# A change to a kernel

A Trainium2 kernel in Tile for eight cores. Each change is traced through the code before it is run; then its result is given, and at the end why.

## The inputs

From the reference program:

~~~python
D_MODEL = 1024
BATCH = 1
SEQ = 1024
DEPTH = 2
EPS = 1e-6
ROPE_THETA = 10000.0
MASK_VALUE = -1e30
DN_HEADS = 4
DN_DK = 128
DN_DV = 128
DN_CONV = 4
DN_CHUNK = 64
SC_CHANNELS = 512
SC_CONV = 3
HG_HEADS = 4
HG_DK = 128
HG_DV = 128
HG_CHUNK = 64
SWA_PATTERNS = ((128, 1), (512, 4), (2048, 16))
SWA_HEADS = 4
SWA_DH = 128
FFN_HIDDEN = -(-8 * D_MODEL // (3 * 256)) * 256
DN_W = DN_HEADS * DN_DK
DN_VW = DN_HEADS * DN_DV
AB_SPLITS = (2 * DN_W + DN_VW, DN_VW, DN_HEADS, DN_HEADS, SC_CHANNELS, SC_CHANNELS, SC_CHANNELS)
AB_IN = sum(AB_SPLITS)
AB_OUT = DN_VW + SC_CHANNELS
HG_W = HG_HEADS * HG_DK
HG_VW = HG_HEADS * HG_DV
SWA_W = len(SWA_PATTERNS) * SWA_HEADS * SWA_DH
CD_SPLITS = (HG_W, HG_W, HG_VW, HG_VW, SWA_W, SWA_W, SWA_W)
CD_IN = sum(CD_SPLITS)
CD_OUT = HG_VW + SWA_HEADS * SWA_DH
N_EVEN = (DEPTH + 1) // 2
N_ODD = DEPTH // 2
kernel_name = 'hybrid_deltanet_shortconv_hgrn2_dilated_swa'
_drawn_inputs = setup_float32
def setup_float32(seed: int = 0) -> dict:
    key = jax.random.key(0)
    keys = iter(jax.random.split(key, 24))
    f32 = jnp.float32
    def dense(shape, fan_in):
        return jax.random.normal(next(keys), shape, f32) * (fan_in ** -0.5)
    def gain(shape):
        return 1.0 + 0.02 * jax.random.normal(next(keys), shape, f32)
    x = jax.random.normal(next(keys), (BATCH, SEQ, D_MODEL), f32)
    norm_mix_g = gain((DEPTH, D_MODEL))
    norm_ffn_g = gain((DEPTH, D_MODEL))
    norm_final_g = gain((D_MODEL,))
    ab_w_in = dense((N_EVEN, D_MODEL, AB_IN), D_MODEL)
    dn_conv_w = dense((N_EVEN, DN_CONV, 2 * DN_W + DN_VW), DN_CONV)
    dn_a_log = jnp.log(jax.random.uniform(next(keys), (N_EVEN, DN_HEADS), f32, 1.0, 16.0))
    dt = jnp.exp(jax.random.uniform(next(keys), (N_EVEN, DN_HEADS), f32, math.log(1e-3), math.log(1e-1)))
    dn_dt_bias = dt + jnp.log(-jnp.expm1(-dt))
    dn_norm_g = gain((N_EVEN, DN_DV))
    sc_conv_w = dense((N_EVEN, SC_CONV, SC_CHANNELS), SC_CONV)
    ab_w_out = dense((N_EVEN, AB_OUT, D_MODEL), AB_OUT)
    cd_w_in = dense((N_ODD, D_MODEL, CD_IN), D_MODEL)
    hg_lower_bounds = 0.1 * jax.random.normal(next(keys), (N_ODD, HG_W), f32)
    hg_norm_g = gain((N_ODD, HG_DV))
    cd_w_out = dense((N_ODD, CD_OUT, D_MODEL), CD_OUT)
    ffn_w_gate = dense((DEPTH, D_MODEL, FFN_HIDDEN), D_MODEL)
    ffn_w_up = dense((DEPTH, D_MODEL, FFN_HIDDEN), D_MODEL)
    ffn_w_down = dense((DEPTH, FFN_HIDDEN, D_MODEL), FFN_HIDDEN)
    return {'x': x, 'norm_mix_g': norm_mix_g, 'norm_ffn_g': norm_ffn_g, 'norm_final_g': norm_final_g,
            'ab_w_in': ab_w_in, 'dn_conv_w': dn_conv_w, 'dn_a_log': dn_a_log, 'dn_dt_bias': dn_dt_bias,
            'dn_norm_g': dn_norm_g, 'sc_conv_w': sc_conv_w, 'ab_w_out': ab_w_out,
            'cd_w_in': cd_w_in, 'hg_lower_bounds': hg_lower_bounds, 'hg_norm_g': hg_norm_g,
            'cd_w_out': cd_w_out, 'ffn_w_gate': ffn_w_gate, 'ffn_w_up': ffn_w_up, 'ffn_w_down': ffn_w_down}
def setup_float32(seed=0):
    import zlib
    import numpy as np
    out = dict(_drawn_inputs(seed))
    spreads = {}
    factors = {'norm_ffn_g': 3.262, 'norm_final_g': 2.998, 'dn_norm_g': 7.178, 'hg_norm_g': 8.0}
    for name, (base, spread) in spreads.items():
        noise = np.random.default_rng([zlib.crc32(name.encode()), seed]).standard_normal(out[name].shape)
        drawn = base * np.exp(spread * noise) if base else spread * noise
        out[name] = jnp.asarray(drawn.astype(out[name].dtype))
    for name, factor in factors.items():
        out[name] = (out[name] * factor).astype(out[name].dtype)
    return out
def setup_inputs():
    return {k: jnp.asarray(v).astype(jnp.bfloat16) for k, v in setup_float32(0).items()}
~~~

## The kernel

This version passes the check below. Parts that the changes do not touch are left out, as marked.

~~~python
import math
import numpy as np
import ml_dtypes
from concourse import mybir
import concourse.bass as bass
from concourse.kernels.custom_comms.mesh import tile_mesh_allgather_device, tile_mesh_alltoall_device
F32, BF = mybir.dt.float32, mybir.dt.bfloat16
ACT = mybir.ActivationFunctionType
ALU = mybir.AluOpType
AX = mybir.AxisListType
G = [list(range(8))]
NEG = -1e30
bf16 = ml_dtypes.bfloat16
DBG = None
NRING = 11
# ... lines 16 to 18 left out
def _consts():
    i = np.arange(128)
    s, t = i[:, None], i[None, :]
    ident = (s == t).astype(np.float32)
    upper = (s <= t).astype(np.float32)
    maskneg = np.where(s <= t, 0.0, NEG).astype(np.float32)
    swap = (s == (t + 64) % 128).astype(np.float32)
# ... lines 26 to 37 left out
    for par in (0, 1):
# ... lines 39 to 49 left out
    sin = np.where(i[:, None] < 64, -np.sin(ang), np.sin(ang))
# ... lines 51 to 53 left out
    msk = c(np.stack([np.concatenate([m, m1, m2], axis=1) for m in m0]))
    rope = c(np.concatenate([cos, sin], axis=1))
# ... lines 56 to 58 left out
def kernel(tc, ins, outs):
    nc = tc.nc
    out = outs[0]
    PE, V, S, P = nc.tensor, nc.vector, nc.scalar, nc.gpsimd
    pid = nc.partition_id()
    head = pid // 2
    half = pid % 2
    ca = pid // 4
    cst_d, cstf_d, msk_d, rope_d, ropep_d, flag_d = [
        nc.inline_tensor(a, name="ct%d" % i) for i, a in enumerate(_consts())
    ]
    def dump(t):
        n = 1
        for d in t.shape[1:]:
            n *= d
        eng = nc.gpsimd if t.dtype != BF else nc.sync
        names = "abcd"[: len(t.shape) - 1]
        if len(names) > 1:
            t = t.rearrange("p %s -> p (%s)" % (" ".join(names), " ".join(names)))
        nn = min(n, 8192)
        eng.dma_start(out=out[0].rearrange("(p x) d -> p (x d)", p=128)[:, 0:nn], in_=t[:, 0:nn])
    from contextlib import ExitStack
    with ExitStack() as es:
        cp = es.enter_context(tc.sbuf_pool(name="const", bufs=1))
        ring = es.enter_context(tc.sbuf_pool(name="ring", bufs=NRING))
        hp = es.enter_context(tc.sbuf_pool(name="hp", bufs=1))
        sp = es.enter_context(tc.sbuf_pool(name="sp", bufs=2))
        pp = es.enter_context(tc.psum_pool(name="pp", bufs=8))
        def ps(shape, dt=F32):
            return pp.tile(shape, dt, name="ps", tag="ps")
        def mm(o, l, r, start=True, stop=True, **kw):
            return PE.matmul(o, lhsT=l, rhs=r, start=start, stop=stop, **kw)
        seg = {"set": None, "acts": []}
        NOSYNC = mybir.DependencyInfo(mybir.DependencyClass.NoSync, mybir.DependencyReason.DATA)
        def actset(name):
            i = S.preload_act_table_set(name).ins
# ... lines 95 to 97 left out
        def A(*a, **kw):
            r = S.activation(*a, **kw).ins
            if seg["set"] is not None:
                tc.add_manual_dep(r, seg["set"].name, NOSYNC, reason="table segment")
# ... lines 102 to 111 stand in the diff
        def load_w(slots, wsrc, i, c0):
            nc.sync.dma_start(out=slots[i // 4][:, :, i % 4, :], in_=wsrc[:, :, bass.ds(head * 128 + c0, 128)])
        def win_slots(n):
            return [ring.tile([128, 8, 4, 128], BF, name="rw%d" % i, tag="r") for i in range((n + 3) // 4)]
        def load_win(name, col0s):
            wsrc = ins[name][0].rearrange("(k p) c -> p k c", p=128)
            slots = win_slots(len(col0s))
# ... lines 119 to 129 stand in the diff
        load_x(0)
        nc.sync.dma_start(out=xhal[:], in_=ins["x"][0][508:512, :])
        g_bc = gload(ins["norm_mix_g"][0:1, :], nc.sync)
        load_x(1)
        cst = cp.tile([128, 128 * 10 + 192], BF, name="cst")
        nc.sync.dma_start(out=cst[:], in_=cst_d[:, :])
        ident = cst[:, 0:128]
        swap = cst[:, 128:256]
        ones = cst[:, 256:384]
        lev = [cst[:, 384 + 128 * i : 512 + 128 * i] for i in range(7)]
        hmask = cst[:, 1280:1472]
# ... lines 141 to 144 left out
        KB, QB, VB, ZB, SIB, GCB, GBB = range(7)
# ... lines 146 to 169 left out
        wout = load_wout("ab_w_out")
        g_ffn = gload(ins["norm_ffn_g"][0:1, :], nc.sync)
        eps = cp.tile([128, 6], F32, name="eps")
        cvals = [1.0, 0.0, 1e-6, math.log(128.0 ** -0.5), 4e-6, math.log(0.5)]
        for i, v in enumerate(cvals):
            V.memset(eps[:, i : i + 1], v)
        onec, zeroc, epsc, lnqc, eps4c, lnhc = [eps[:, i : i + 1] for i in range(6)]
        cols = cp.tile([128, 17], F32, name="cols")
        pt = ps([128, 17], BF)
        PE.transpose(pt[:], rows[:], ident[0:17, 0:17])
        V.tensor_copy(cols[:], pt[:])
        diag = cp.tile([128, 15, 128], BF, name="diag")
        for i in range(15):
            P.tensor_scalar(diag[:, i, :], ident, cols[:, i : i + 1], None, ALU.mult)
        nega = cp.tile([128, 2], F32, name="nega")
# ... lines 185 to 191 stand in the diff
            res = []
# ... lines 193 to 198 stand in the diff
                dt_ = ring.tile([128, 4, 1024], BF, name="rd", tag="r")
                nc.sync.dma_start(out=dt_[:, 0 : w // 128, :], in_=ds_[:, i * 4 : i * 4 + w // 128, :])
                res.append((gt, ut, dt_, w))
            return res
        def sumsq(h, junk, n=128):
            st = sp.tile([128, 4], F32, name="st", tag="st", bufs=4)
            A(junk, h, ACT.Square, bias=zeroc[0:n], accum_out=st[0:n, 0:1])
            return st
        def rstd_of(h, junk, n=128):
            st = sumsq(h, junk, n)
            A(st[0:n, 1:2], st[0:n, 0:1], ACT.Ln, bias=epsc[0:n], scale=1.0 / 1024)
            A(st[0:n, 2:3], st[0:n, 1:2], ACT.Exp, bias=zeroc[0:n], scale=-0.5)
            return st[0:n, 2:3]
        def rms(h, g, dst, n=128):
            r = rstd_of(h, dst, n)
            V.scalar_tensor_tensor(dst, h, r, g[0:n], ALU.mult, ALU.mult)
        def transpose_to(hn, dst_of, n=128):
            p_ = ps([128, 8, n], BF)
            for k in range(8):
                PE.transpose(p_[:, k, :], hn[0:n, k * 128 : k * 128 + 128], ident[0:n, 0:n])
            V.tensor_copy(dst_of(0, 4), p_[:, 0:4, :])
            S.copy(dst_of(4, 8), p_[:, 4:8, :])
        def norm_T(h, g):
            hn = sp.tile([128, 1024], BF, name="hn", tag="hn")
# ... lines 223 to 226 left out
        def scaled_T(h, g):
            hn = sp.tile([128, 1024], BF, name="hn", tag="hn")
            hT = sp.tile([128, 8, 128], BF, name="hT", tag="hT", bufs=1)
            junk = sp.tile([128, 1024], BF, name="hj", tag="hn")
# ... lines 231 to 235 left out
            for n in range(2):
                cs = slice(n * 512, n * 512 + 512)
                V.tensor_tensor(hn[:, cs], h[:, cs], g[:, cs], ALU.mult)
                p_ = ps([128, 4, 128], BF)
# ... lines 240 to 246 left out
        def allgather(srcs, pool):
            dst = [pool.tile([128, 8, x.shape[1]], BF, name="ev%d" % j) for j, x in enumerate(srcs)]
            with tc.collective(replica_groups=G, shared_outs=[d[:] for d in dst], sems=len(srcs)) as cc:
                incs = [cc.remote_dma_broadcast_einops(d[:], x, remote_sem=sm_, repeat="R p f -> S p R f")
                        for d, x, sm_ in zip(dst, srcs, cc.sems)]
                for d, inc, sm_ in zip(dst, incs, cc.sems):
                    cc.wait_inc(sm_, inc, acquire=[d[:]])
            return dst
        def out_proj(lhs, h):
            hn_ = hp.tile([128, 1024], F32, name="h", tag="h", bufs=2)
            for n in range(2):
                p_ = ps([128, 512])
# ... lines 259 to 262 left out
        def sigmoid(dst, x, neg=-1.0):
            e = sp.tile([128, 512], F32, name="sge", tag="sge", bufs=2)
            n = dst.shape[-1]
            A(e[:, 0:n], x, ACT.Exp, bias=zeroc, scale=neg)
            A(e[:, 0:n], e[:, 0:n], ACT.Ln, bias=onec)
            A(dst, e[:, 0:n], ACT.Exp, bias=zeroc, scale=-1.0)
        def rsqrt(dst, src, e, scale=1.0, lnmul=None):
# ... lines 270 to 272 left out
        def ffn(h, hTr, ws):
            hT, rh, rr = hTr
            with tc.sbuf_pool(name="ffn", bufs=2) as fp:
                d0, d1 = ps([128, 512]), ps([128, 512])
                def up(i):
                    gt, ut, dt_, w = ws[i]
                    pg, pu = ps([128, 512]), ps([128, 512])
# ... lines 280 to 290 left out
                def down(i, hd):
                    gt, ut, dt_, w = ws[i]
                    nb = w // 128
# ... lines 294 to 299 left out
                def down2(i, ht):
                    dt_, w = ws[i][2:]
                    nb = w // 128
# ... lines 303 to 306 left out
                with tc.manual_schedule(engines={mybir.EngineType.PE}):
                    hds = [up(0)]
                    for i in range(1, 6):
                        hds.append(up(i))
# ... lines 311 to 313 left out
                V.tensor_tensor(hn_[:, 0:512], d0[:], h[:, 0:512], ALU.add)
                V.tensor_tensor(hn_[:, 512:1024], d1[:], h[:, 512:1024], ALU.add)
            return hn_
        def state_exchange(sbf, pool):
            ev = pool.tile([128, 8, 128], BF, name="sev", tag="sev", bufs=1)
            tile_mesh_allgather_device(tc, ev[:], sbf, "R p f -> S p R f", replica_groups=G)
            sin = pool.tile([128, 128], BF, name="sin", tag="sin", bufs=1)
            V.tensor_scalar(sin[:], ev[:, bass.ds(head * 2, 1), :].rearrange("p a f -> p (a f)"), flag[:, 0:1], None, ALU.mult)
            return sin
# ... lines 323 to 328 stand in the diff
            rsqrt(rs[:], pss[:], e, 1.0 / 128)
            og = pool.tile([128, 512], F32, name="og", tag="og", bufs=1)
            V.tensor_tensor(og[:], psO[:], gate[:], ALU.mult)
            r = "p (b t) -> p b t"
            V.tensor_tensor(dst, og[:].rearrange(r, b=4), rs[:].rearrange(r, b=4), ALU.mult)
        ring0 = load_ffn(0)
# ... lines 335 to 349 stand in the diff
            V.tensor_copy(wsel[:, :, 0:1], w8[:, :, bass.ds(head, 1)])
            V.tensor_copy(wsel[:, :, 1:2], w8[:, :, bass.ds(head + 4, 1)])
            pab = ps([128, 4, 2])
            for c in range(4):
                for k in range(8):
                    mm(pab[:, c, :], hTh[:, k, c * 128 : c * 128 + 128], wsel[:, k, :],
# ... lines 356 to 358 left out
            V.tensor_scalar(axx, pab[:, :, 1], nega[:, 1:2], None, ALU.add)
            A(aab, axx, ACT.Abs, bias=zeroc)
            A(e1, aab, ACT.Exp, bias=zeroc, scale=-1.0)
            A(l1, e1, ACT.Ln, bias=onec)
            A(bx, pab[:, :, 0], ACT.Exp, bias=zeroc, scale=-1.0)
            V.tensor_scalar(bx, bx, 1.0, None, ALU.add)
# ... lines 365 to 371 stand in the diff
            hal = ap.tile([128, 5, 4], BF, name="hal")
            def proj_steps(i, box):
                if i in (KB, QB, VB, SIB, GCB):
                    hi = (KB, QB, VB, SIB, GCB).index(i)
                    phal = ps([128, 4])
                    for k in range(8):
                        mm(phal[:], wab(i, k), hThal[:, k, :], start=k == 0, stop=k == 7)
                    V.tensor_scalar(hal[:, hi, :], phal[:], flag[:, 0:1], None, ALU.mult)
                box.append(ps([128, 512]))
                for k in range(8):
                    mm(box[0][:], wab(i, k), own(k), start=k == 0, stop=k == 7)
                    yield
# ... lines 384 to 393 left out
            def conv(i, p_):
# ... lines 395 to 401 left out
                dst = ap.tile([128, 512], BF, name="s%d" % i)
# ... lines 403 to 414 left out
            pq = proj(QB)
            conv(KB, pk)
            pv = proj(VB)
# ... lines 418 to 425 left out
            conv(VB, pv)
# ... lines 427 to 430 left out
            A(egc, gc[:], ACT.Exp, bias=zeroc)
            V.scalar_tensor_tensor(kbc, beta, -1.0, egc, ALU.mult, ALU.mult)
            V.tensor_tensor(kdc, pgr[:, :, 127], gc[:], ALU.subtract)
            A(kdc, kdc, ACT.Exp, bias=zeroc)
# ... lines 435 to 441 stand in the diff
                A(DT[:, c, :], gm[:, c, :], ACT.Exp, bias=ngc[:, c : c + 1])
            bDT = ap.tile([128, 4, 128], BF, name="bDT")
            V.tensor_tensor(bDT[:], pbr[:].rearrange("p (a b) -> p a b", a=4), DT[:], ALU.mult)
            def filler():
                b1 = []
                yield from proj_steps(SIB, b1)
                si = ap.tile([128, 512], BF, name="si")
                S.copy(si[:], b1[0][:])
                b2 = []
                yield from proj_steps(GCB, b2)
# ... lines 452 to 467 left out
            zg = ap.tile([128, 512], BF, name="zg")
            mix = ap.tile([128, 8, 256], BF, name="mix")
# ... lines 470 to 477 left out
            ptk = ps([128, 4, 2, 128], BF)
# ... lines 479 to 518 left out
            for i in range(1, 7):
# ... lines 520 to 531 left out
                for g in range(2):
                    X, XT, nW = Xs[g], XTs[g], nWs[g]
# ... lines 534 to 549 left out
            X = Xf
# ... lines 551 to 555 left out
            ZT = ap.tile([128, 4, 128], BF, name="ZT")
# ... lines 557 to 580 left out
            psO = ps([128, 512])
            pz_ = ps([128, 4, 128])
            for c in range(4):
# ... lines 584 to 591 left out
                V.scalar_tensor_tensor(SPb2[:], SPf[:], gtot[:, c : c + 1], pS[:], ALU.mult, ALU.add)
                if c < 3:
                    V.scalar_tensor_tensor(SPf2[:], SPf[:], gtot[:, c : c + 1], pS[:], ALU.mult, ALU.add)
                fill(2)
                SPf, SPb = SPf2, SPb2
            S.copy(ZT[:], pz_[:])
            sin = state_exchange(SPb[:, 0, :], ap)
            mm(psO[:], sin[:], ZT[:].rearrange("p a b -> p (a b)"), start=False, stop=True)
            fill(100)
            if DBG == "oT":
# ... lines 602 to 608 stand in the diff
            tile_mesh_alltoall_device(tc, mixr[:], mix[:], "R p S f -> S p R f", replica_groups=G)
        def lhs_ab(kt):
            ty, hh = kt // 4, kt % 4
            return mixr[:, bass.ds(ca + 2 * hh, 1), ty * 128 : ty * 128 + 128].rearrange("p a t -> p (a t)")
        h1 = out_proj(lhs_ab, h0)
        hTr = scaled_T(h1, g_ffn)
# ... lines 615 to 789 stand in the diff
                for c in range(4):
# ... lines 791 to 808 stand in the diff
                nb1 = min(b + 1, 3)
                nb2 = b + 1
                specs = [
                    (0, nb0, ks[0][:, t0 * 128 : (2 * b + 2) * 128], msk[:, 384 - nb0 * 128 : 384], [v0[:, t0 + j, :] for j in range(nb0)]),
                    (1, nb1, ks[1][:, (b + 1 - nb1) * 128 : (b + 1) * 128], msk[:, 768 - nb1 * 128 : 768], [v12[:, 0, b + 1 - nb1 + j, :] for j in range(nb1)]),
# ... lines 814 to 838 stand in the diff
                    tp = ps([128, 5, 128], BF)
                    for j in range(g0, g1):
                        PE.transpose(tp[:, j - g0, :], Pm[:, j, :], ident)
                    if g0 == 0:
# ... lines 843 to 853 stand in the diff
        swr = hp.tile([128, 4, 128], BF, name="swr")
        for q in range(2):
            V.tensor_copy(swr[:].rearrange("p h (j q) -> p h j q", q=2)[:, :, :, q], mr.rearrange("p (h q) f -> p h q f", q=2)[:, :, q, 128:192])
        def lhs_cd(kt):
            ty, hh = kt // 4, kt % 4
            if ty == 0:
                return mr[:, bass.ds(ca + 2 * hh, 1), 0:128].rearrange("p a t -> p (a t)")
# ... lines 861 to 863 left out
        g_bc = gload(ins["norm_final_g"][:].unsqueeze(0), P)
        h4 = ffn(h3, hTr, ring1)
# ... lines 866 to 871 left out
~~~

## The check

Each version is built for the chip and then run in the instruction-level simulator with its race detector on. The run must end, and the outputs must be finite and agree with the reference within bounds. A version can fail by a data race, a semaphore race, a deadlock, NaN or inf, wrong values, a read of memory that it has not written, or a refusal by the build. The simulator fills memory that was never written with NaN and refuses most reads of bytes that still belong to an earlier tile. Tile gives a tile its slot at its first write; tiles of one tag take their slots in the order in which the code first writes them, while other ready work may be reordered; a deadlock over slots is found when the kernel is built. The race detector takes semaphore waits and drains, with what follows from them, as order. Queue order serves between TensorE's matmuls and transposes, except in the row-tile case below; on another engine it does not order a compute instruction's write after an earlier compute instruction's read, whatever the distance. It also counts as data races, when nothing orders them, two engines on one PSUM bank and 32-partition quadrant, reads included; two matmuls from different row tiles of one tiling mode into one bank and quadrant; and two Pool instructions in which different Q7 cores both read or both write the same 16 partitions, the cores being counted from each operand's start partition. A wait on an engine's compute instruction covers its earlier compute instructions. Most reads of SBUF or PSUM bytes last written under another tensor's name are refused, padding included.

## Change 1, to the kernel above

~~~diff
--- before.py
+++ after.py
@@ -102,10 +102,16 @@
             seg["acts"].append(r)
         actset(LNEXP)
         def gload(src, eng):
-            g = sp.tile([128, 1024], BF, name="gbc", tag="gbc")
+            g = sp.tile([128, 1024], BF, name="gbc", tag="gbc", bufs=3)
             eng.dma_start(out=g[:], in_=src.partition_broadcast(128).rearrange("a b c -> a (b c)"))
             return g
         xin = ring.tile([128, 4, 1024], BF, name="xin", tag="r")
+        wz = cp.tile([128, 512], BF, name="wz")
+        V.memset(wz[:], 0.0)
+        def warm(n):
+            t = ps([128, 512])
+            for _ in range(n):
+                mm(t[:], wz[:, 0:128], wz[:])
         xhal = sp.tile([4, 1024], BF, name="xhal", tag="hn")
         def load_x(b):
             nc.sync.dma_start(out=xin[:, b, :], in_=ins["x"][0][bass.ds(half * 512 + b * 128, 128), :])
@@ -119,11 +125,13 @@
             for i, c0 in enumerate(col0s):
                 load_w(slots, wsrc, i, c0)
             return lambda i, k: slots[i // 4][:, k, i % 4, :]
-        def load_wout(name):
+        def load_wout(name, gate=None):
             src = ins[name][0].rearrange("(k p) n -> p k n", p=128)
             slots = []
             for i in range(2):
                 t = ring.tile([128, 4, 1024], BF, name="ro%d" % i, tag="r")
+                if gate is not None and i == 0:
+                    gate(t)
                 nc.sync.dma_start(out=t[:], in_=src[:, 4 * i : 4 * i + 4, :])
                 slots.append(t)
             return lambda kt, n: slots[kt // 4][:, kt % 4, n * 512 : n * 512 + 512]
@@ -185,7 +193,7 @@
         A(nega[:, 0:1], ald[:, 0:1], ACT.Exp, bias=zeroc)
         V.tensor_scalar(nega[:, 0:1], nega[:, 0:1], -1.0, None, ALU.mult)
         V.tensor_copy(nega[:, 1:2], ald[:, 1:2])
-        def load_ffn(l):
+        def load_ffn(l, gate=None):
             gs = ins["ffn_w_gate"][l].rearrange("(k p) c -> p k c", p=128)
             us = ins["ffn_w_up"][l].rearrange("(k p) c -> p k c", p=128)
             ds_ = ins["ffn_w_down"][l].rearrange("(k p) c -> p k c", p=128)
@@ -193,6 +201,8 @@
             for i in range(6):
                 w = 512 if i < 5 else 256
                 gt = ring.tile([128, 8, 512], BF, name="rg", tag="r")
+                if gate is not None and i == 0:
+                    gate(gt)
                 nc.sync.dma_start(out=gt[:, :, 0:w], in_=gs[:, :, i * 512 : i * 512 + w])
                 ut = ring.tile([128, 8, 512], BF, name="ru", tag="r")
                 nc.sync.dma_start(out=ut[:, :, 0:w], in_=us[:, :, i * 512 : i * 512 + w])
@@ -323,6 +333,7 @@
         def gated_norm(psO, gate, dst, pool, e):
             sq = pool.tile([128, 512], BF, name="sq", tag="sq", bufs=2)
             A(sq[:], psO[:], ACT.Square, bias=zeroc)
+            yield
             pss = ps([128, 512])
             mm(pss[:], ones, sq[:])
             rs = pool.tile([128, 512], F32, name="rs", tag="rs", bufs=1)
@@ -335,15 +346,20 @@
         with tc.sbuf_pool(name="ab", bufs=1) as ap:
             hTh = ap.tile([128, 8, 512], BF, name="hTh")
             hThal = ap.tile([128, 8, 4], BF, name="hThal")
-            hnh = ap.tile([4, 1024], BF, name="hnh")
-            rms(xhal[:], g_bc, hnh[:], 4)
-            transpose_to(hnh, lambda a, z: hThal[:, a:z, :], 4)
             for b in range(4):
-                hn = sp.tile([128, 1024], BF, name="hn", tag="hn")
-                r = rstd_of(xin[:, b, :], hn[:])
-                V.tensor_scalar(hn[:], xin[:, b, :], r, None, ALU.mult)
-                V.tensor_tensor(hn[:], hn[:], g_bc[:], ALU.mult)
-                transpose_to(hn, lambda a, z, b=b: hTh[:, a:z, b * 128 : b * 128 + 128])
+                xg = ap.tile([128, 1024], BF, name="xg", tag="xg", bufs=3)
+                junk = sp.tile([128, 1024], BF, name="junk", tag="hn")
+                V.tensor_tensor(xg[:], xin[:, b, :], g_bc[:], ALU.mult)
+                r = rstd_of(xin[:, b, :], junk[:])
+                V.tensor_scalar(xg[:], xg[:], r, None, ALU.mult)
+                p_ = ps([128, 8, 128], BF)
+                for k in range(8):
+                    PE.transpose(p_[:, k, :], xg[:, k * 128 : k * 128 + 128], ident)
+                V.tensor_copy(hTh[:, :, b * 128 : b * 128 + 128], p_[:])
+                if b == 1:
+                    r = rstd_of(xhal[:], junk[0:4], 4)
+                    V.scalar_tensor_tensor(xhal[:], xhal[:], r, g_bc[0:4], ALU.mult, ALU.mult)
+                    transpose_to(xhal, lambda a, z: hThal[:, a:z, :], 4)
             def own(k):
                 return hTh[:, k, :]
             wsel = ap.tile([128, 8, 2], BF, name="wsel")
@@ -365,7 +381,7 @@
             V.reciprocal(beta, bx)
             V.scalar_tensor_tensor(gg, axx, 0.0, l1, ALU.max, ALU.add)
             V.tensor_scalar(gg, gg, nega[:, 0:1], None, ALU.mult)
-            gU = ap.tile([128, 4, 128], F32, name="gU")
+            gU = ap.tile([128, 4, 128], F32, name="gU", tag="gU")
             P.tensor_tensor(gU[:], upper.unsqueeze(1).to_broadcast([128, 4, 128]), gg.unsqueeze(2).to_broadcast([128, 4, 128]), ALU.mult)
             bI = ap.tile([128, 4, 128], BF, name="bI")
             P.tensor_tensor(bI[:], ident.unsqueeze(1).to_broadcast([128, 4, 128]), beta.unsqueeze(2).to_broadcast([128, 4, 128]), ALU.mult)
@@ -435,7 +451,7 @@
             A(gtot, pgr[:, :, 127], ACT.Exp, bias=zeroc)
             egr = ap.tile([128, 4, 128], BF, name="egr")
             A(egr[:], pgr[:], ACT.Exp, bias=zeroc)
-            gm = ap.tile([128, 4, 128], F32, name="gm")
+            gm = ap.tile([128, 4, 128], F32, name="gU", tag="gU")
             V.tensor_tensor(gm[:], pgr[:], maskneg.unsqueeze(1).to_broadcast([128, 4, 128]), ALU.add)
             DT = ap.tile([128, 4, 128], BF, name="DT")
             for c in range(4):
@@ -602,7 +618,8 @@
                 oo = ap.tile([128, 512], F32, name="oo")
                 V.tensor_copy(oo[:], psO[:])
                 dump(oo[:])
-            gated_norm(psO, zg, mix[:, bass.ds(half * 4, 4), 0:128], ap, epsc)
+            for _ in gated_norm(psO, zg, mix[:, bass.ds(half * 4, 4), 0:128], ap, epsc):
+                pass
             if DBG == "mix":
                 dump(mix[:].rearrange("p a b c d -> p (a b c d)"))
             mixr = hp.tile([128, 8, 256], BF, name="mixr", tag="mixr")
@@ -615,175 +632,201 @@
         g_bc = gload(ins["norm_mix_g"][1:2, :], P)
         cdoff = [0, 512, 1024, 1536] + [2048 + p * 512 for p in range(3)] + [3584 + p * 512 for p in range(3)] + [5120 + p * 512 for p in range(3)]
         wcd = load_win("cd_w_in", cdoff)
-        wout_cd = load_wout("cd_w_out")
-        ring1 = load_ffn(1)
+        tabs = ring.tile([128, 3328], BF, name="tabs", tag="r")
+        nc.sync.dma_start(out=tabs[:, 0:2048], in_=rope_d[:, :])
+        nc.sync.dma_start(out=tabs[:, 2048:3328], in_=msk_d[bass.ds(half, 1), :, :].rearrange("a p c -> p (a c)"))
         h2 = ffn(h1, hTr, ring0)
-        wout = wout_cd
         if DBG == "h2":
             dump(h2[:])
         hT = norm_T(h2, g_bc)
         g_ffn = gload(ins["norm_ffn_g"][1:2, :], P)
         with tc.sbuf_pool(name="cd", bufs=1) as ap:
-            msk = ap.tile([128, 1280], BF, name="msk")
-            nc.scalar.dma_start(out=msk[:], in_=msk_d[bass.ds(half, 1), :, :].rearrange("a p c -> p (a c)"))
-            rope = ap.tile([128, 2, 1024], BF, name="rope")
-            nc.scalar.dma_start(out=rope[:].rearrange("p a t -> p (a t)"), in_=rope_d[:, :])
+            rope = tabs[:, 0:2048].rearrange("p (a t) -> p a t", a=2)
+            msk = tabs[:, 2048:3328]
             evs = allgather([hT[:, 2 * j : 2 * j + 2, :].rearrange("p k t -> p (k t)") for j in range(4)], ap)
             ev4 = [e[:].rearrange("p r (k t) -> p r k t", k=2) for e in evs]
             evp = [e[:].rearrange("p r (k j q) -> p r k j q", k=2, q=2) for e in evs]
             wc = wcd
+            def after_gather(t):
+                V.tensor_copy(t[:, 0, 0:1], evs[3][:, 0, 0:1])
+            wout = load_wout("cd_w_out", after_gather)
+            ring1 = load_ffn(1, after_gather)
             def own(k):
                 return ev4[k // 2][:, bass.ds(half * 4, 4), k % 2, :]
             def par(k):
                 return evp[k // 2][:, :, k % 2, :, bass.ds(half, 1)].rearrange("p r j q -> p r (j q)")
+            v3 = lambda t, r: t[:].rearrange("p (r t) -> p r t", r=r)
             def projT(i, rhs, shp):
                 p_ = ps([128, 512])
                 for k in range(8):
-                    mm(p_[:].rearrange("p (r t) -> p r t", r=shp), wc(i, k), rhs(k), start=k == 0, stop=k == 7)
+                    mm(v3(p_, shp), wc(i, k), rhs(k), start=k == 0, stop=k == 7)
                 return p_
-            pf = projT(1, own, 4)
+            mix = ap.tile([128, 8, 192], BF, name="mix2")
+            P.memset(mix[:], 0.0)
+            AT = ap.tile([128, 4, 128], BF, name="AT")
+            P.memset(AT[:], 0.0)
+            qks = []
+            for j in range(2):
+                a_, b_ = [ap.tile([128, 512], BF, name="%s%d" % (n, j), tag="%s%d" % (n, j)) for n in ("qt", "kt")]
+                P.memset(a_[:], 0.0)
+                P.memset(b_[:], 0.0)
+                qks.append((a_, b_))
+            Q_ = ap.tile([128, 512], F32, name="Qf", tag="Qf")
+            P.memset(Q_[:], 1.0)
+            cpre = ap.tile([128, 4], F32, name="cpre")
+            V.memset(cpre[:, 0:1], 1.0)
+            manual = es.enter_context(ExitStack())
+            manual.enter_context(tc.manual_schedule(engines={mybir.EngineType.PE}))
             f_ = ap.tile([128, 512], F32, name="Pf")
             k_ = ap.tile([128, 512], BF, name="hk")
+            q_ = ap.tile([128, 512], BF, name="hq")
+            zg = ap.tile([128, 512], BF, name="zg")
+            Vh = ap.tile([128, 4, 128], BF, name="Vh")
+            def hg():
+                pd = [ps([128, 3, 128]), ps([128, 3, 128])]
+                for li, b in enumerate((0, 1, 2, 4, 8, 16, 32, 64)):
+                    if b:
+                        v4 = lambda t: t[:].rearrange("p (n two b) -> p n two b", two=2, b=b)
+                        nb = 512 // (2 * b)
+                        Pv, Qv = v4(f_), v4(Q_)
+                        qt, kt = qks[li % 2]
+                        V.tensor_tensor(v4(qt)[:, :, 1, :], v4(q_)[:, :, 1, :], Pv[:, :, 1, :], ALU.mult)
+                        V.tensor_tensor(v4(kt)[:, :, 0, :], v4(k_)[:, :, 0, :], Qv[:, :, 0, :], ALU.mult)
+                        V.tensor_tensor(Qv[:, :, 0, :], Qv[:, :, 0, :], Pv[:, :, 1, b - 1 : b].to_broadcast([128, nb, b]), ALU.mult)
+                        V.tensor_tensor(Pv[:, :, 1, :], Pv[:, :, 1, :], Pv[:, :, 0, b - 1 : b].to_broadcast([128, nb, b]), ALU.mult)
+                    else:
+                        qt, kt = q_, k_
+                    yield
+                    if b <= 16:
+                        mi = 5 if b == 0 else li - 1
+                        tgt = pd[mi // 3][:, mi % 3, :]
+                        for blk in range(16):
+                            a, c = blk % 4, blk // 4
+                            mm(tgt[32 * a : 32 * a + 32, 32 * c : 32 * c + 32], kt[:, blk * 32 : blk * 32 + 32], qt[:, blk * 32 : blk * 32 + 32], tile_position=(0, 32 * a), skip_group_check=True)
+                    elif b == 32:
+                        p32 = ps([128, 4, 32])
+                        for c in range(4):
+                            for g in range(2):
+                                o = c * 128 + g * 64
+                                mm(p32[64 * g : 64 * g + 32, c, :], kt[:, o : o + 32], qt[:, o + 32 : o + 64], tile_position=(0, 64 * g), skip_group_check=True)
+                        for g in range(2):
+                            S.copy(AT[64 * g : 64 * g + 32, :, 64 * g + 32 : 64 * g + 64], p32[64 * g : 64 * g + 32])
+                    else:
+                        p64 = ps([64, 4, 64])
+                        for c in range(4):
+                            o = c * 128
+                            mm(p64[:, c, :], kt[:, o : o + 64], qt[:, o + 64 : o + 128])
+                        S.copy(AT[0:64, :, 64:128], p64[:])
+                f4 = f_[:].rearrange("p (c t) -> p c t", c=4)
+                qc = ap.tile([128, 512], BF, name="qc")
+                kc = ap.tile([128, 512], BF, name="kc", tag="kc")
+                V.tensor_tensor(kc[:], k_[:], Q_[:], ALU.mult)
+                V.tensor_tensor(qc[:], q_[:], f_[:], ALU.mult)
+                dm = ap.tile([128, 6, 4, 32], BF, name="dm")
+                hm4 = hmask.rearrange("p (m t) -> p m t", m=6)
+                for j in range(2):
+                    V.tensor_tensor(dm[:, 3 * j : 3 * j + 3], pd[j][:].rearrange("p m (c t) -> p m c t", c=4),
+                                    hm4[:, 3 * j : 3 * j + 3, :].unsqueeze(2).to_broadcast([128, 3, 4, 32]), ALU.mult)
+                dr = ap.tile([128, 128], F32, name="dr")
+                V.tensor_reduce(dr[:], dm[:].rearrange("p m c t -> p (c t) m"), AX.X, ALU.add)
+                for a in range(4):
+                    S.copy(AT[32 * a : 32 * a + 32, :, 32 * a : 32 * a + 32], dr[32 * a : 32 * a + 32, :].rearrange("p (c t) -> p c t", c=4))
+                for c in range(1, 4):
+                    P.tensor_tensor(cpre[:, c : c + 1], cpre[:, c - 1 : c], f4[:, c - 1, 127:128], ALU.mult)
+                ZT = ap.tile([128, 512], BF, name="ZT")
+                for c in range(4):
+                    P.tensor_scalar(ZT[:, c * 128 : c * 128 + 128], qc[:, c * 128 : c * 128 + 128], cpre[:, c : c + 1], None, ALU.mult)
+                yield
+                ptk = ps([128, 4, 128], BF)
+                for c in range(4):
+                    PE.transpose(ptk[:, c, :], kc[:, c * 128 : c * 128 + 128], ident)
+                kcT = ap.tile([128, 4, 128], BF, name="kcT")
+                S.copy(kcT[:], ptk[:])
+                yield
+                pkv = ps([128, 4, 128])
+                for c in range(4):
+                    mm(pkv[:, c, :], kcT[:, c, :], Vh[:, c, :])
+                Sbs, Sf = [], None
+                for c in range(4):
+                    Sb2 = ap.tile([128, 128], BF, name="Sb%d" % c)
+                    Sf2 = ap.tile([128, 128], F32, name="Sf", tag="Sf", bufs=2)
+                    if c == 0:
+                        V.tensor_copy(Sf2[:], pkv[:, 0, :])
+                        V.tensor_copy(Sb2[:], Sf2[:])
+                    else:
+                        V.scalar_tensor_tensor(Sf2[:], Sf[:], f4[:, c, 127:128], pkv[:, c, :], ALU.mult, ALU.add)
+                        V.tensor_copy(Sb2[:], Sf2[:])
+                    Sf = Sf2
+                    Sbs.append(Sb2)
+                sin = state_exchange(Sbs[3][:], ap)
+                yield
+                psO = ps([128, 512])
+                for c in range(4):
+                    cs = slice(c * 128, c * 128 + 128)
+                    mm(psO[:, cs], Vh[:, c, :], AT[:, c, :], start=c == 0, stop=False)
+                    if c:
+                        mm(psO[:, cs], Sbs[c - 1][:], qc[:, cs], start=False, stop=False)
+                yield
+                mm(psO[:], sin[:], ZT[:], start=False, stop=True)
+                yield from gated_norm(psO, zg, mix[:, bass.ds(half * 4, 4), 0:128], ap, epsc)
+            pf, pq, pg = [ps([128, 512]) for _ in range(3)]
+            for k in range(8):
+                for i, p_ in ((1, pf), (0, pq), (3, pg)):
+                    mm(v3(p_, 4), wc(i, k), own(k), start=k == 0, stop=k == 7)
             sigmoid(f_[:], pf[:])
-            sigmoid(k_[:], pf[:], 1.0)
-            pq = projT(0, own, 4)
-            sq_ = ap.tile([128, 512], F32, name="sgq", tag="Qf")
+            V.tensor_scalar(k_[:], f_[:], -1.0, 1.0, ALU.mult, ALU.add)
+            sq_ = ap.tile([128, 512], F32, name="og", tag="og", bufs=1)
             sigmoid(sq_[:], pq[:])
-            q_ = ap.tile([128, 512], BF, name="hq")
             V.tensor_tensor(q_[:], sq_[:], pq[:], ALU.mult)
-            pg = projT(3, own, 4)
-            zg = ap.tile([128, 512], BF, name="zg")
-            sigmoid(zg[:], pg[:])
-            P.tensor_scalar(zg[:], zg[:], cols[:, 16:17], None, ALU.mult)
             pv = ps([128, 4, 128])
             for c in range(4):
                 for k in range(8):
                     mm(pv[:, c, :], ev4[k // 2][:, bass.ds(half * 4 + c, 1), k % 2, :].rearrange("p a t -> p (a t)"), wc(2, k), start=k == 0, stop=k == 7)
-            Vh = ap.tile([128, 4, 128], BF, name="Vh")
             S.copy(Vh[:], pv[:])
-            Q_ = ap.tile([128, 512], F32, name="Qf", tag="Qf")
-            V.memset(Q_[:], 1.0)
-            AT = ap.tile([128, 4, 128], BF, name="AT")
-            P.memset(AT[:], 0.0)
-            qks = []
-            for j in range(2):
-                a_, b_ = ap.tile([128, 512], BF, name="qt%d" % j, tag="qt%d" % j), ap.tile([128, 512], BF, name="kt%d" % j, tag="kt%d" % j)
-                P.memset(a_[:], 0.0)
-                P.memset(b_[:], 0.0)
-                qks.append((a_, b_))
-            pd = [ps([128, 3, 128]), ps([128, 3, 128])]
-            for li, b in enumerate((0, 1, 2, 4, 8, 16, 32, 64)):
-                if b:
-                    v4 = lambda t: t[:].rearrange("p (n two b) -> p n two b", two=2, b=b)
-                    nb = 512 // (2 * b)
-                    Pv, Qv = v4(f_), v4(Q_)
-                    qt, kt = qks[li % 2]
-                    V.tensor_tensor(v4(qt)[:, :, 1, :], v4(q_)[:, :, 1, :], Pv[:, :, 1, :], ALU.mult)
-                    V.tensor_tensor(v4(kt)[:, :, 0, :], v4(k_)[:, :, 0, :], Qv[:, :, 0, :], ALU.mult)
-                    V.tensor_tensor(Qv[:, :, 0, :], Qv[:, :, 0, :], Pv[:, :, 1, b - 1 : b].to_broadcast([128, nb, b]), ALU.mult)
-                    V.tensor_tensor(Pv[:, :, 1, :], Pv[:, :, 1, :], Pv[:, :, 0, b - 1 : b].to_broadcast([128, nb, b]), ALU.mult)
-                else:
-                    qt, kt = q_, k_
-                if b <= 16:
-                    mi = 5 if b == 0 else li - 1
-                    tgt = pd[mi // 3][:, mi % 3, :]
-                    for blk in range(16):
-                        a, c = blk % 4, blk // 4
-                        mm(tgt[32 * a : 32 * a + 32, 32 * c : 32 * c + 32], kt[:, blk * 32 : blk * 32 + 32], qt[:, blk * 32 : blk * 32 + 32], tile_position=(0, 32 * a), skip_group_check=True)
-                elif b == 32:
-                    p32 = ps([128, 4, 32])
-                    for c in range(4):
-                        for g in range(2):
-                            o = c * 128 + g * 64
-                            mm(p32[64 * g : 64 * g + 32, c, :], kt[:, o : o + 32], qt[:, o + 32 : o + 64], tile_position=(0, 64 * g), skip_group_check=True)
-                    for g in range(2):
-                        S.copy(AT[64 * g : 64 * g + 32, :, 64 * g + 32 : 64 * g + 64], p32[64 * g : 64 * g + 32])
-                else:
-                    p64 = ps([64, 4, 64])
-                    for c in range(4):
-                        o = c * 128
-                        mm(p64[:, c, :], kt[:, o : o + 64], qt[:, o + 64 : o + 128])
-                    S.copy(AT[0:64, :, 64:128], p64[:])
-            dm = ap.tile([128, 6, 4, 32], BF, name="dm")
-            hm4 = hmask.rearrange("p (m t) -> p m t", m=6)
-            for j in range(2):
-                V.tensor_tensor(dm[:, 3 * j : 3 * j + 3], pd[j][:].rearrange("p m (c t) -> p m c t", c=4),
-                                hm4[:, 3 * j : 3 * j + 3, :].unsqueeze(2).to_broadcast([128, 3, 4, 32]), ALU.mult)
-            dr = ap.tile([128, 128], F32, name="dr")
-            V.tensor_reduce(dr[:], dm[:].rearrange("p m c t -> p (c t) m"), AX.X, ALU.add)
-            for a in range(4):
-                S.copy(AT[32 * a : 32 * a + 32, :, 32 * a : 32 * a + 32], dr[32 * a : 32 * a + 32, :].rearrange("p (c t) -> p c t", c=4))
-            f4 = f_[:].rearrange("p (c t) -> p c t", c=4)
-            qc = ap.tile([128, 512], BF, name="qc")
-            kc = ap.tile([128, 512], BF, name="kc", tag="kc")
-            V.tensor_tensor(qc[:], q_[:], f_[:], ALU.mult)
-            V.tensor_tensor(kc[:], k_[:], Q_[:], ALU.mult)
-            cpre = ap.tile([128, 4], F32, name="cpre")
-            V.memset(cpre[:, 0:1], 1.0)
-            for c in range(1, 4):
-                V.tensor_tensor(cpre[:, c : c + 1], cpre[:, c - 1 : c], f4[:, c - 1, 127:128], ALU.mult)
-            ZT = ap.tile([128, 512], BF, name="ZT")
-            for c in range(4):
-                V.tensor_scalar(ZT[:, c * 128 : c * 128 + 128], qc[:, c * 128 : c * 128 + 128], cpre[:, c : c + 1], None, ALU.mult)
-            ptk = ps([128, 4, 128], BF)
-            for c in range(4):
-                PE.transpose(ptk[:, c, :], kc[:, c * 128 : c * 128 + 128], ident)
-            kcT = ap.tile([128, 4, 128], BF, name="kcT")
-            S.copy(kcT[:], ptk[:])
-            pkv = ps([128, 4, 128])
-            for c in range(4):
-                mm(pkv[:, c, :], kcT[:, c, :], Vh[:, c, :])
-            psO = ps([128, 512])
-            Sf = Sb = None
-            for c in range(4):
-                cs = slice(c * 128, c * 128 + 128)
-                mm(psO[:, cs], Vh[:, c, :], AT[:, c, :], start=c == 0, stop=False)
-                if c:
-                    mm(psO[:, cs], Sb[:], qc[:, cs], start=False, stop=False)
-                Sb2 = ap.tile([128, 128], BF, name="Sb", tag="Sb", bufs=2)
-                Sf2 = ap.tile([128, 128], F32, name="Sf", tag="Sf", bufs=2)
-                if c == 0:
-                    V.tensor_copy(Sf2[:], pkv[:, 0, :])
-                else:
-                    V.scalar_tensor_tensor(Sf2[:], Sf[:], f4[:, c, 127:128], pkv[:, c, :], ALU.mult, ALU.add)
-                V.tensor_copy(Sb2[:], Sf2[:])
-                Sf, Sb = Sf2, Sb2
-            sin = state_exchange(Sb[:], ap)
-            mm(psO[:], sin[:], ZT[:], start=False, stop=True)
-            mix = ap.tile([128, 8, 192], BF, name="mix2")
-            P.memset(mix[:], 0.0)
-            if DBG == "hg":
-                oo = ap.tile([128, 512], F32, name="oo")
-                V.tensor_copy(oo[:], psO[:])
-                dump(oo[:])
-            gated_norm(psO, zg, mix[:, bass.ds(half * 4, 4), 0:128], ap, epsc)
+            sigmoid(zg[:], pg[:])
+            P.tensor_scalar(zg[:], zg[:], cols[:, 16:17], None, ALU.mult)
+            hgs = hg()
+            next(hgs)
+            pend = []
             def roped(i, rhs, shp, tab, dst):
                 p_ = projT(i, rhs, shp)
                 xb = ap.tile([128, 512], BF, name="xb", tag="xb", bufs=2)
                 S.copy(xb[:], p_[:])
-                pr = ps([128, 512])
-                mm(pr[:], swap, xb[:])
                 t1 = ap.tile([128, 512], BF, name="t1", tag="t1", bufs=2)
                 P.tensor_tensor(t1[:], xb[:], tab[0], ALU.mult)
-                t2 = ap.tile([128, 512], BF, name="t2", tag="t2", bufs=2)
-                V.tensor_tensor(t2[:], pr[:], tab[1], ALU.mult)
-                V.tensor_tensor(dst, t1[:], t2[:], ALU.add)
-            rp = rope[:].rearrange("p a (j q) -> p a j q", q=2)
+                def rest():
+                    pr = ps([128, 512])
+                    mm(pr[:], swap, xb[:])
+                    t2 = ap.tile([128, 512], BF, name="t2", tag="t2", bufs=2)
+                    V.tensor_tensor(t2[:], pr[:], tab[1], ALU.mult)
+                    V.tensor_tensor(dst, t1[:], t2[:], ALU.add)
+                return rest
+            def flush(r):
+                if pend:
+                    pend.pop()()
+                if r is not None:
+                    pend.append(r)
+                next(hgs, None)
+            rp = rope.rearrange("p a (j q) -> p a j q", q=2)
             tabp = tuple(rp[:, i, :, bass.ds(half, 1)].rearrange("p j q -> p (j q)") for i in range(2))
-            qs, ks = [], []
             k0 = ap.tile([128, 1024], BF, name="k0T")
+            qs = [ap.tile([128, 512], BF, name="qT%d" % p) for p in range(3)]
+            ks = [k0] + [ap.tile([128, 512], BF, name="kT%d" % p) for p in (1, 2)]
             for n in range(2):
-                roped(7, lambda k, n=n: ev4[k // 2][:, 4 * n : 4 * n + 4, k % 2, :], 4,
-                      (rope[:, 0, n * 512 : n * 512 + 512], rope[:, 1, n * 512 : n * 512 + 512]), k0[:, n * 512 : n * 512 + 512])
-            ks.append(k0)
+                flush(roped(7, lambda k, n=n: ev4[k // 2][:, 4 * n : 4 * n + 4, k % 2, :], 4,
+                            (rope[:, 0, n * 512 : n * 512 + 512], rope[:, 1, n * 512 : n * 512 + 512]), k0[:, n * 512 : n * 512 + 512]))
             for p in range(3):
-                q = ap.tile([128, 512], BF, name="qT%d" % p, tag=("qt0", "kt0", "qt1")[p])
-                roped(4 + p, par, 8, tabp, q[:])
-                qs.append(q)
-            for p in (1, 2):
-                k = ap.tile([128, 512], BF, name="kT%d" % p, tag=("kt1", "kc")[p - 1])
-                roped(7 + p, par, 8, tabp, k[:])
-                ks.append(k)
+                flush(roped(4 + p, par, 8, tabp, qs[p][:]))
+                if p:
+                    flush(roped(7 + p, par, 8, tabp, ks[p][:]))
+            v12 = ap.tile([128, 2, 4, 128], BF, name="v12")
+            vts = []
+            for p in range(2):
+                pv = projT(11 + p, par, 8)
+                vt = ap.tile([128, 512], BF, name="vt%d" % p)
+                S.copy(vt[:], pv[:])
+                vts.append(vt)
+                flush(None)
             v0 = ap.tile([128, 8, 128], BF, name="v0")
             for n in range(2):
                 pv = ps([128, 4, 128])
@@ -791,18 +834,14 @@
                     for k in range(8):
                         mm(pv[:, c, :], ev4[k // 2][:, 4 * n + c, k % 2, :], wc(10, k), start=k == 0, stop=k == 7)
                 S.copy(v0[:, 4 * n : 4 * n + 4, :], pv[:])
-            v12 = ap.tile([128, 2, 4, 128], BF, name="v12")
-            for p in range(2):
-                pv = projT(11 + p, par, 8)
-                vt = ap.tile([128, 512], BF, name="vt", tag="xb", bufs=2)
-                S.copy(vt[:], pv[:])
                 ptv = ps([128, 4, 128], BF)
                 for c in range(4):
-                    PE.transpose(ptv[:, c, :], vt[:, c * 128 : c * 128 + 128], ident)
-                V.tensor_copy(v12[:, p], ptv[:])
+                    PE.transpose(ptv[:, c, :], vts[n][:, c * 128 : c * 128 + 128], ident)
+                V.tensor_copy(v12[:, n], ptv[:])
+                next(hgs, None)
             sc = 128.0 ** -0.5
             psD = ps([128, 512])
-            for b in range(4):
+            def scores(b):
                 qsl = slice(b * 128, b * 128 + 128)
                 t0 = max(0, 2 * b - 1)
                 nb0 = 2 * b + 2 - t0
@@ -814,25 +853,35 @@
                     (2, nb2, ks[2][:, 0 : nb2 * 128], msk[:, 1280 - nb2 * 128 : 1280], [v12[:, 1, j, :] for j in range(nb2)]),
                 ]
                 mx = ap.tile([128, 4], F32, name="mx", tag="mx", bufs=2)
+                banks, vs = [], []
+                for p, n, kk, mk, vv in specs:
+                    if not banks or banks[-1][1] + n > 4:
+                        banks.append([ps([128, 512]), 0])
+                    bk = banks[-1]
+                    reg = bk[0][:, bk[1] * 128 : (bk[1] + n) * 128]
+                    mm(reg, ident, mk, stop=False)
+                    mm(reg, qs[p][:, qsl], kk, start=False)
+                    bk[1] += n
+                    vs += vv
+                for j, (t, n) in enumerate(banks):
+                    V.tensor_reduce(mx[:, j : j + 1], t[:, 0 : n * 128], AX.X, ALU.max)
+                return b, mx, banks, vs
+            def soft(b, mx, banks, vs):
                 l_ = ap.tile([128, 5], F32, name="l_", tag="l_", bufs=2)
                 Pm = ap.tile([128, 10, 128], BF, name="Pm", tag="Pm", bufs=2)
-                scs = []
-                for p, n, kk, mk, _ in specs:
-                    s_ = ps([128, 512])
-                    mm(s_[:, 0 : n * 128], ident, mk, stop=False)
-                    mm(s_[:, 0 : n * 128], qs[p][:, qsl], kk, start=False)
-                    V.tensor_reduce(mx[:, p : p + 1], s_[:, 0 : n * 128], AX.X, ALU.max)
-                    scs.append(s_)
-                V.tensor_reduce(mx[:, 3:4], mx[:, 0:3], AX.X, ALU.max)
+                nb = len(banks)
+                V.tensor_reduce(mx[:, 3:4], mx[:, 0:nb], AX.X, ALU.max)
                 V.tensor_scalar(mx[:, 3:4], mx[:, 3:4], -sc, None, ALU.mult)
                 o = 0
-                for (p, n, _, _, _), s_ in zip(specs, scs):
-                    A(Pm[:, o : o + n, :].rearrange("p a b -> p (a b)"), s_[:, 0 : n * 128], ACT.Exp, bias=mx[:, 3:4], scale=sc, accum_out=l_[:, p : p + 1])
+                for j, (t, n) in enumerate(banks):
+                    A(Pm[:, o : o + n, :].rearrange("p a b -> p (a b)"), t[:, 0 : n * 128], ACT.Exp, bias=mx[:, 3:4], scale=sc, accum_out=l_[:, j : j + 1])
                     o += n
-                V.tensor_reduce(l_[:, 3:4], l_[:, 0:3], AX.X, ALU.add)
+                V.tensor_reduce(l_[:, 3:4], l_[:, 0:nb], AX.X, ALU.add)
                 V.reciprocal(l_[:, 4:5], l_[:, 3:4])
                 V.tensor_scalar(Pm[:, 0:o, :], Pm[:, 0:o, :], l_[:, 4:5], None, ALU.mult)
-                vs = [v for s5 in specs for v in s5[4]]
+                return b, Pm, o, vs
+            def attend(b, Pm, o, vs):
+                qsl = slice(b * 128, b * 128 + 128)
                 PT = ap.tile([128, 10, 128], BF, name="PT", tag="PT", bufs=2)
                 for g0 in range(0, o, 5):
                     g1 = min(o, g0 + 5)
@@ -843,11 +892,27 @@
                         S.copy(PT[:, g0:g1, :], tp[:, 0 : g1 - g0, :])
                     else:
                         V.tensor_copy(PT[:, g0:g1, :], tp[:, 0 : g1 - g0, :])
-                for j in range(o):
-                    mm(psD[:, qsl], vs[j], PT[:, j, :], start=j == 0, stop=j == o - 1)
+                def pv():
+                    for j in range(o):
+                        mm(psD[:, qsl], vs[j], PT[:, j, :], start=j == 0, stop=j == o - 1)
+                return pv
+            next(hgs, None)
+            sc_ = scores(0)
+            next(hgs, None)
+            prev = None
+            for b in range(4):
+                nxt = scores(b + 1) if b < 3 else None
+                if prev is not None:
+                    prev()
+                next(hgs, None)
+                prev = attend(*soft(*sc_))
+                next(hgs, None)
+                sc_ = nxt
+            prev()
+            for _ in hgs:
+                pass
             S.copy(mix[:, :, 128:192], psD[:].rearrange("p (s j) -> p s j", s=8))
-            if DBG == "mix2":
-                dump(mix[:])
+            manual.close()
             mixr2 = hp.tile([128, 8, 256], BF, name="mixr", tag="mixr")
             mr = mixr2[:].rearrange("p a b -> p (a b)")[:, 0 : 8 * 192].rearrange("p (a b) -> p a b", a=8)
             tile_mesh_alltoall_device(tc, mr, mix[:], "R p S f -> S p R f", replica_groups=G)
~~~

### Trace

1. Hunks in order.
 - `gload`: tag "gbc" goes to three slots. `wz` (1 KiB) and `warm` are added.
 - `load_wout` and `load_ffn`: an optional `gate` writes the first ring tile before its DMA.
 - `gated_norm` becomes a generator with one `yield`.
 - The input norm loses `hnh`, gains `xg` (three slots) and uses `junk` on tag "hn". `xhal` is normalised in place at `b == 1`.
 - `gm` moves onto tag "gU".
 - In the cd part, `rope` and `msk` move into ring tile `tabs`, and weight loads are gated on the gather. HGRN becomes generator `hg` interleaved with RoPE and attention, with PE under `manual_schedule`. Scores are packed into shared banks.

2. `warm` has no printed caller, and `wz` is memset only. No read precedes its write.

3. Tag "hn" has two slots. Can it jam? `xhal` holds one from its DMA until the transposes at b=1. junk0 takes the other, and its only accessor is the Square ACTIVATE, so it is released. junk1 takes that slot; `rstd_of(xhal[:], junk[0:4], 4)` writes it again. Then `transpose_to(xhal, ...)` frees `xhal`, and junk2 and junk3 have slots. The order of first writes is xhal, junk0, junk1, junk2, with each predecessor freed by earlier code.

4. Input norm values: xg = x·g, then times r per partition. The order of factors differs from before by one bf16 rounding. `p_` is [128,8,128] BF, 2 KiB, one bank. `hThal` is written by `transpose_to` halves 0:4 and 4:8, and `hTh` by every b, so both are complete before use.

5. `gm` on tag "gU" with one slot: its first write reads `pgr` and waits for the release of `gU`. The readers of `gU` are in lines left out; `pgr` is complete at that point, and no printed later line names `gU`. Nothing printed makes a cycle.

6. Ring order: wcd takes 4 slots (13 columns), tabs 1, wout 2, ring1 18, with NRING=11. `tabs` is 3328·2 = 6656 bytes, below the 8192-byte slot. Both halves are written: 0:2048 from rope and 2048:3328 from msk.
 - Gate: `V.tensor_copy(t[:, 0, 0:1], evs[3][:, 0, 0:1])` is [128,1] on both sides, and the DMA then rewrites all of `t` (w=512 at i=0). Tile tracks the WAW.
 - Cycle? 4+1+2 = 7 leaves four slots for ring1, freed by ffn(0), which precedes the gather anyway. Later ring1 tiles wait for wcd and tabs, whose readers need no ring1 tile. No cycle.

7. Names: `out_proj` reads `wout` at call time, and it is rebound before the second call. `rope` and `msk` are now APs; `rope.rearrange` drops the `[:]` accordingly.

8. Step through `hg`. The first `next` only reaches the yield at b=0. Call 2 does the b=0 matmuls and the vector work of b=1. Flushes 1 to 7 are calls 2 to 8, so call 8 does the b=32 matmuls and prepares b=64. Call 9 does b=64, dm, dr, AT, kc, qc, cpre and ZT. Call 10 does ptk. Call 11 (v0, n=0) does pkv, the states and the exchange. Call 12 starts psO. Call 13, before `scores(0)`, adds `sin` and squares. Call 14 finishes `gated_norm`. All later calls return None. The mix columns 0:128 are therefore written, and 128:192 by `psD` at the end.

9. Does `f_` change before k_ reads it? `V.tensor_scalar(k_[:], f_[:], -1.0, 1.0, ...)` precedes call 2, the first to modify `f_`. 1−f equals the old sigmoid of −x; cancellation at f near 1 stays small beside bf16 rounding. `Q_` is memset to 1.0 and AT, qt, kt to 0 before use. qt/kt alternate by li%2, so matmuls of level li are traced before level li+2 rewrites them.

10. Pool: `cpre` is a chain over partitions 0–127 from the same start, so each core keeps its own 16 partitions. Operands are SBUF, which is legal. `cpre[:, 0:1]` is memset by V.

11. RoPE deferral: `flush(roped(...))` writes the new xb before the previous `rest` runs, so two xb and two t1 are alive, with bufs=2. The seventh rest runs at the first `flush(None)`, before any scores. qT and kT have own tags, and `vt0`, `vt1` own tiles; no slot is held across a needed write.

12. Score banks: n per spec is (2,1,1), (3,2,2), (3,3,3), (3,3,4). Packing gives 1, 2, 3, 3 banks with totals 4, 7, 9, 10, and Pm holds 10. mx uses columns 0..2 and 3, and l_ 0..2, 3, 4. In a shared bank, `mm(reg, ident, mk, stop=False)` starts a group and clears bits over the bank; the Trainium skill's PSUM page says bits, not data, are cleared. The earlier region is already finished by `mm(reg, qs[p][:, qsl], kk, start=False)`, so nothing is lost. The reduction covers exactly n·128 written columns. The sum over banks equals the sum over patterns, and `vs` follows the same order.

13. PSUM with PE in code order: is there a point needing more than 8 tiles whose release needs later PE work? At the start, pf, pq, pg and pv make 4, freed by S and V. During RoPE, pd (2), p_, pr and p32 make about 5. At `scores(0)`, psO and one bank, then pss. In the loop at b=2: scores2 holds 3, scores3 3 and psD 1, seven in all. `tp` takes the eighth; the next waits for scores2, released by `soft` on V and S. psD gets its slot at the first `prev()`. No PE cycle appears.

14. psD: `start=j == 0` clears bits across the bank, but each 128-column group ends before the next. psO: c=0 starts, and c=1..3 find clear bits and overwrite, then accumulate; other matmuls between go to other banks. PT(b) is read by `prev()` before PT(b+1) is allocated; mx has two live, bufs=2.

15. State exchange inside the PE manual schedule: PE blocks at the `sin` matmul, but every core's Sbs[3] depends only on earlier PE work. Each core runs the same order. What a collective adds inside `manual_schedule` is not printed. `manual.close()` precedes the alltoall and `ffn`.

16. Space: ab grows 6−2−2 KiB. In cd, new qT, kT and vt take 7 KiB and states 0.5, less 6.5 KiB for rope and msk. With wz and gbc the total growth is about 5 KiB at most. The full total cannot be formed because tiles are left out.

17. Weighing: no fault found. The riskiest new access is the shared score bank read and restarted, closed by the finished group before each new start; next the deferred PE order, closed by the count of at most eight tiles. The remaining doubt is unseen space and the collective inside the manual block. The forecast is a pass.

Verdict before the run: it passes the check (chance of passing: 80 in 100).

### Result

The version passed the check.

## Why change 1 passed

A near version deadlocked:

~~~text
concourse.bass_interp.DeadlockException: Deadlock detected!
Tile gbc_989 (needed by I-990, InstDMACopy from kernel.py::106) is waiting for a slot of tag 'gbc' (without tag= or offset=, a tile's tag is its name) of pool 'sp' (bufs=2); all of that tag's slots are held by gbc_124, gbc_162.
Tile rg_207 (needed by I-208, InstDMACopy from kernel.py::207) is waiting for a slot of tag 'r' of pool 'ring' (bufs=11); all of that tag's slots are held by rd_199, rd_205, rg_195, rg_201, ro0_158, ro1_160, ru_197, ru_203, rw0_140, rw1_141, xin_117.
If the tiles on a line above must be live at the same time, raise bufs= for their tag or give some of them another tag.
[cut]
~~~

From that version to this one (the hunks that bear on the fault; 3 others are left out):

~~~diff
--- before.py
+++ after.py
@@ -103,9 +103,8 @@
         actset(LNEXP)
         def gload(src, eng):
-            g = sp.tile([128, 1024], BF, name="gbc", tag="gbc")
+            g = sp.tile([128, 1024], BF, name="gbc", tag="gbc", bufs=3)
             eng.dma_start(out=g[:], in_=src.partition_broadcast(128).rearrange("a b c -> a (b c)"))
             return g
         xin = ring.tile([128, 4, 1024], BF, name="xin", tag="r")
-        xg = ring.tile([128, 4, 1024], BF, name="xg", tag="r")
         wz = cp.tile([128, 512], BF, name="wz")
         V.memset(wz[:], 0.0)
@@ -348,17 +347,18 @@
             hTh = ap.tile([128, 8, 512], BF, name="hTh")
             hThal = ap.tile([128, 8, 4], BF, name="hThal")
-            hnh = ap.tile([4, 1024], BF, name="hnh")
-            junk = ap.tile([128, 1024], BF, name="junk")
             for b in range(4):
-                V.tensor_tensor(xg[:, b, :], xin[:, b, :], g_bc[:], ALU.mult)
+                xg = ap.tile([128, 1024], BF, name="xg", tag="xg", bufs=3)
+                junk = sp.tile([128, 1024], BF, name="junk", tag="hn")
+                V.tensor_tensor(xg[:], xin[:, b, :], g_bc[:], ALU.mult)
                 r = rstd_of(xin[:, b, :], junk[:])
-                V.tensor_scalar(xg[:, b, :], xg[:, b, :], r, None, ALU.mult)
+                V.tensor_scalar(xg[:], xg[:], r, None, ALU.mult)
                 p_ = ps([128, 8, 128], BF)
                 for k in range(8):
-                    PE.transpose(p_[:, k, :], xg[:, b, k * 128 : k * 128 + 128], ident)
+                    PE.transpose(p_[:, k, :], xg[:, k * 128 : k * 128 + 128], ident)
                 V.tensor_copy(hTh[:, :, b * 128 : b * 128 + 128], p_[:])
                 if b == 1:
-                    rms(xhal[:], g_bc, hnh[:], 4)
-                    transpose_to(hnh, lambda a, z: hThal[:, a:z, :], 4)
+                    r = rstd_of(xhal[:], junk[0:4], 4)
+                    V.scalar_tensor_tensor(xhal[:], xhal[:], r, g_bc[0:4], ALU.mult, ALU.mult)
+                    transpose_to(xhal, lambda a, z: hThal[:, a:z, :], 4)
             def own(k):
                 return hTh[:, k, :]
~~~

The place most likely to break is the input norm, because its product `xg` needs storage while the weight prefetch fills the ring.

The message names eleven holders of tag 'r': xin, two rw, two ro, and two each of rg, ru and rd (1+2+2+6). `load_ffn(0)` writes 18 tiles on that tag, so `rg_207` waits.

In the near version `xg` was also a ring tile. Its `tile()` call came early, but its first write, `V.tensor_tensor(xg[:, b, :], xin[:, b, :], g_bc[:], ALU.mult)`, came after those loads in the code. A tile gets its slot at its first write, in code order for its tag; that settled Tile rule decides the case. So `xg` stood behind `rg_207`. No holder could go: `xin` still had to be read into `xg`, and the weights' readers need the norm's result. `gbc_124` stayed held by the same unexecuted product and `gbc_162` by the later FFN norm, so the 'gbc' line is likely a consequence.

Here `xg = ap.tile([128, 1024], BF, name="xg", tag="xg", bufs=3)` takes the product off the ring. The norm runs, `xin` is released, and the loads go on. `bufs=3` on "gbc" adds room for an earlier prefetch; whether it is needed by itself was not run.

On a chip. No chip run of this version is shown, and a pass in the simulator leaves that open.

The trace in hindsight. The step that should have decided it, step 6, counts the ring only for wcd, tabs, wout and ring1 (4+1+2, then four slots). It never counts `load_ffn(0)`, where 1+2+2+6 fills all eleven and `xin` must be freed through `xg`. Step 3 checks tag "hn" and step 4 the values, but neither asks where `xg` gets its slot. Step 17 ranks the shared score bank first.

Recounted and right: the banks 1, 2, 3, 3 with totals 4, 7, 9, 10; the fourteen `hg` calls; at most eight PSUM tiles. Steps 5, 15 and 16 left doubts on unprinted `gU` readers, the collective under `manual_schedule` and total space; the pass settles them for the build and simulator only.

To carry over. When a change puts an intermediate on a ring tag shared with prefetched weights, list that tag's first writes in code order and check that its slot does not come behind loads that need its own source tile released.
